# A change to a kernel

A Trainium2 kernel in Tile. Each change is traced through the code before it is run; then its result is given, and at the end why.

## The reference

~~~python
import jax, jax.numpy as jnp
from jax import lax
import numpy as np
D_MODEL = 1024
BATCH = 1
SEQ = 256
DEPTH = 2
N_MIXERS = 2
N_FOX = (DEPTH + 1) // 2
N_HGRN = DEPTH // 2
FOX_HEADS = 16
FOX_HEAD_DIM = D_MODEL // FOX_HEADS
FOX_BLOCK_Q = 128
HGRN_EXPAND = 128
HGRN_HEADS = D_MODEL // HGRN_EXPAND
HGRN_CHUNK = 64
D_FF = ((8 * D_MODEL // 3 + 127) // 128) * 128
N_SUB = 3
EPS = 1e-6
kernel_name = "fox_hgrn2_macaron_adaln_hybrid"
def _normal(k, shape, scale):
    return jax.random.normal(k, shape, jnp.float32) * scale
def setup_inputs(seed: int = 0) -> dict:
    key = jax.random.key(seed)
    ks = jax.random.split(key, 16)
    D, F = D_MODEL, D_FF
    return {
        "x": _normal(ks[0], (BATCH, SEQ, D), 1.0),
        "c": _normal(ks[1], (BATCH, D), 1.0),
        "ada_w": _normal(ks[2], (DEPTH, D, N_SUB * 3 * D), D ** -0.5),
        "ada_b": _normal(ks[3], (DEPTH, N_SUB * 3 * D), 0.02),
        "norm_g": 1.0 + _normal(ks[4], (DEPTH, N_SUB, D), 0.02),
        "ffn_w_up": _normal(ks[5], (DEPTH, 2, D, 2 * F), D ** -0.5),
        "ffn_w_down": _normal(ks[6], (DEPTH, 2, F, D), F ** -0.5),
        "fox_w_in": _normal(ks[7], (N_FOX, D, 4 * D + FOX_HEADS), D ** -0.5),
        "fox_b_f": 2.0 + _normal(ks[8], (N_FOX, FOX_HEADS), 0.5),
        "fox_w_out": _normal(ks[9], (N_FOX, D, D), D ** -0.5),
        "hgrn_w_in": _normal(ks[10], (N_HGRN, D, 4 * D), D ** -0.5),
        "hgrn_norm_g": 1.0 + _normal(ks[11], (N_HGRN, D), 0.02),
        "hgrn_w_out": _normal(ks[12], (N_HGRN, D, D), D ** -0.5),
        "hgrn_lb_logits": _normal(ks[13], (DEPTH, D), 0.5),
        "final_norm_g": 1.0 + _normal(ks[14], (D,), 0.02),
    }
def rms_norm(x, g):
    xf = x.astype(jnp.float32)
    y = xf * lax.rsqrt(jnp.mean(xf * xf, axis=-1, keepdims=True) + EPS)
    return (y * g.astype(jnp.float32)).astype(x.dtype)
def swiglu(h, w_up, w_down):
    a, b = jnp.split(h @ w_up, 2, axis=-1)
    return (jax.nn.silu(a) * b) @ w_down
def fox_attention(h, w_in, b_f, w_out):
    B, S, D = h.shape
    H, Dh, BQ = FOX_HEADS, FOX_HEAD_DIM, FOX_BLOCK_Q
    proj = h @ w_in
    heads = lambda t: t.reshape(B, S, H, Dh).transpose(0, 2, 1, 3)
    q = heads(proj[..., 0:D])
    k = heads(proj[..., D:2 * D])
    v = heads(proj[..., 2 * D:3 * D])
    g = proj[..., 3 * D:4 * D]
    logf = jax.nn.log_sigmoid((proj[..., 4 * D:] + b_f).astype(jnp.float32))
    cum = jnp.cumsum(logf, axis=1).transpose(0, 2, 1)
    nb = S // BQ
    q_blocks = q.reshape(B, H, nb, BQ, Dh).transpose(2, 0, 1, 3, 4)
    c_blocks = cum.reshape(B, H, nb, BQ).transpose(2, 0, 1, 3)
    k_pos = jnp.arange(S)
    scale = Dh ** -0.5
    def block(args):
        qb, cb, start = args
        s = (jnp.einsum('bhqd,bhkd->bhqk', qb, k).astype(jnp.float32) * scale
             + cb[..., None] - cum[:, :, None, :])
        q_pos = start + jnp.arange(BQ)
        s = jnp.where(k_pos[None, :] <= q_pos[:, None], s, -jnp.inf)
        p = jax.nn.softmax(s, axis=-1)
        return jnp.einsum('bhqk,bhkd->bhqd', p.astype(v.dtype), v)
    o = lax.map(block, (q_blocks, c_blocks, jnp.arange(nb) * BQ))
    o = o.transpose(1, 0, 3, 2, 4).reshape(B, S, D)
    o = o * jax.nn.sigmoid(g)
    return o @ w_out
def hgrn2(h, w_in, lb, g_norm, w_out):
    B, S, D = h.shape
    H, K, C = HGRN_HEADS, HGRN_EXPAND, HGRN_CHUNK
    nc = S // C
    proj = (h @ w_in).astype(jnp.float32)
    q = proj[..., 0:D]
    f = lb + (1.0 - lb) * jax.nn.sigmoid(proj[..., D:2 * D])
    v = jax.nn.silu(proj[..., 2 * D:3 * D])
    g = proj[..., 3 * D:4 * D]
    logf = jnp.log(f)
    k = 1.0 - f
    to_chunks = lambda t: t.reshape(B, nc, C, H, K).transpose(1, 0, 3, 2, 4)
    tri = jnp.tril(jnp.ones((C, C), dtype=bool))
    def step(state, inp):
        qc, kc, vc, gc = inp
        G = jnp.cumsum(gc, axis=2)
        o_inter = jnp.einsum('bhtk,bhkv->bhtv', qc * jnp.exp(G), state)
        diff = G[:, :, :, None, :] - G[:, :, None, :, :]
        decay = jnp.exp(jnp.where(tri[:, :, None], diff, -jnp.inf))
        A = jnp.einsum('bhtk,bhsk,bhtsk->bhts', qc, kc, decay)
        o_intra = jnp.einsum('bhts,bhsv->bhtv', A, vc)
        G_last = G[:, :, -1, :]
        state = (jnp.exp(G_last)[..., None] * state
                 + jnp.einsum('bhsk,bhsv->bhkv', kc * jnp.exp(G_last[:, :, None, :] - G), vc))
        return state, o_inter + o_intra
    state0 = jnp.zeros((B, H, K, K), jnp.float32)
    _, o = lax.scan(step, state0, (to_chunks(q), to_chunks(k), to_chunks(v), to_chunks(logf)))
    o = o.transpose(1, 0, 3, 2, 4)
    o = o * lax.rsqrt(jnp.mean(o * o, axis=-1, keepdims=True) + EPS)
    o = o * g_norm.astype(jnp.float32).reshape(H, K)
    o = o.reshape(B, S, D) * jax.nn.silu(g)
    return o.astype(h.dtype) @ w_out
def reference(x, c, ada_w, ada_b, norm_g, ffn_w_up, ffn_w_down, fox_w_in, fox_b_f,
              fox_w_out, hgrn_w_in, hgrn_norm_g, hgrn_w_out, hgrn_lb_logits, final_norm_g):
    B, S, D = x.shape
    cond = jax.nn.silu(c)
    sm = jax.nn.softmax(hgrn_lb_logits.astype(jnp.float32), axis=0)
    lower_bounds = jnp.cumsum(sm, axis=0) - sm[0]
    for i in range(DEPTH):
        mod = (cond @ ada_w[i] + ada_b[i]).reshape(B, N_SUB, 3, 1, D)
        h = rms_norm(x, norm_g[i, 0]) * (1.0 + mod[:, 0, 1]) + mod[:, 0, 0]
        x = x + 0.5 * mod[:, 0, 2] * swiglu(h, ffn_w_up[i, 0], ffn_w_down[i, 0])
        h = rms_norm(x, norm_g[i, 1]) * (1.0 + mod[:, 1, 1]) + mod[:, 1, 0]
        j = i // N_MIXERS
        if i % N_MIXERS == 0:
            y = fox_attention(h, fox_w_in[j], fox_b_f[j], fox_w_out[j])
        else:
            y = hgrn2(h, hgrn_w_in[j], lower_bounds[i], hgrn_norm_g[j], hgrn_w_out[j])
        x = x + mod[:, 1, 2] * y
        h = rms_norm(x, norm_g[i, 2]) * (1.0 + mod[:, 2, 1]) + mod[:, 2, 0]
        x = x + 0.5 * mod[:, 2, 2] * swiglu(h, ffn_w_up[i, 1], ffn_w_down[i, 1])
    return rms_norm(x, final_norm_g)
_drawn_inputs = setup_inputs
def setup_inputs(seed=0):
    import zlib
    import numpy as np
    out = dict(_drawn_inputs(seed))
    spreads = {}
    factors = {}
    for name, (base, spread) in spreads.items():
        noise = np.random.default_rng([zlib.crc32(name.encode()), seed]).standard_normal(out[name].shape)
        drawn = base * np.exp(spread * noise) if base else spread * noise
        out[name] = __import__('jax').numpy.asarray(drawn.astype(out[name].dtype))
    for name, factor in factors.items():
        out[name] = (out[name] * factor).astype(out[name].dtype)
    return out
~~~

## The kernel

This version passes the check below. Parts that the changes do not touch are left out, as marked.

~~~python
import math
from contextlib import ExitStack
import numpy as np
import concourse.bacc as bacc
import concourse.bass as bass
import concourse.tile as tile
from concourse import mybir
from concourse.bass_utils import run_bass_kernel_spmd
F32 = mybir.dt.float32
F32R = mybir.dt.float32r
BF16 = mybir.dt.bfloat16
I32 = mybir.dt.int32
AF = mybir.ActivationFunctionType
ALU = mybir.AluOpType
AX = mybir.AxisListType
P = 128
S = 256
D = 1024
KC = D // P
FF = 2816
NF = FF // P
NSUB = 3
EPS = 1e-6
FH, FD = 16, 64
HH = 8
LEV = [64, 32, 16, 8, 4, 2, 1]
NEG = -1e30
RAW_BUFS = 7
SPLIT_AHEAD = 2
SUM_LAG = 40
FOLD = (4, 4)
H_LAG = 0
HEAD = 4
PE_PARTS = (1,)
HS = S + 2
def shape_constants():
    i = np.arange(P)
    ident = np.eye(P, dtype=np.float32)
    causal = np.where(i[None, :] > i[:, None], np.float32(NEG), np.float32(0)).astype(np.float32)
    lcross = (i[:, None] > i[None, :]).astype(np.float32)
    rcross = (i[:, None] <= i[None, :]).astype(np.float32)
    tl = []
    masks = np.zeros((P, len(LEV), 64), np.int32)
    for li, b in enumerate(LEV):
        T = np.zeros((P, P), np.float32)
        for t in range(P):
            g0 = t // (2 * b) * (2 * b)
            mid = g0 + b
            if t >= mid:
                T[mid:t + 1, t] = 1
            else:
                T[t + 1:mid, t] = 1
        tl.append(T)
        for c in range(64):
            g, r = divmod(c, b)
            masks[g * 2 * b:g * 2 * b + b, li, c] = 1
    sel4 = np.zeros((P, 4), np.float32)
    sel1 = np.zeros((P, 1), np.float32)
    for j in range(4):
        sel4[32 * j, j] = 1
        sel1[32 * j, 0] = 1
    selq = np.zeros((P, 16), np.float32)
    for h in range(16):
        selq[h, h] = -8
        selq[64 + h, h] = -8
    consts = np.concatenate([ident, causal, sel4, selq, sel1], axis=1)
    tmat = np.concatenate([lcross] + tl + [rcross], axis=1)
    return (np.ascontiguousarray(consts), np.ascontiguousarray(tmat),
            np.ascontiguousarray(masks.reshape(P, -1)))
class Trunk:
    def __init__(self, ctx, tc, a, out, subs, final):
# ... lines 72 to 75 left out
        self.subs = subs
        self.final = final
        pool = lambda n, b, **k: ctx.enter_context(tc.tile_pool(name=n, bufs=b, **k))
        self.cp = pool("const", 1)
        self.rawp = pool("raw", RAW_BUFS)
        self.wp = pool("wh", SPLIT_AHEAD + 1)
        self.wk = pool("work", 2)
# ... lines 83 to 89 left out
    def bank(self, name):
        return self.aux.tile([P, 512], F32, tag="aux", name=name)
    def acc(self, name):
        return self.mm.tile([P, 512], F32, tag="mm", name=name)
    def w(self, name):
        return self.wk.tile([P, S], F32, tag="w", name=name, bufs=8)
    def side(self, key, gen, urgent=False):
        self.done.discard(key)
        if urgent:
            self.active.append([self.now, key, gen, True])
        else:
            self.waiting.append((key, gen))
    def advance(self, task):
        try:
            lag = next(task[2])
            task[0] = self.now + lag
        except StopIteration:
            self.active.remove(task)
            self.done.add(task[1])
    def refill(self):
        while self.waiting and sum(not t[3] for t in self.active) < self.max_active:
            key, gen = self.waiting.pop(0)
            self.active.append([self.now, key, gen, False])
    def tick(self, n=1):
        for _ in range(n):
            self.now += 1
            self.pump()
            self.refill()
            for t in list(self.active):
                if t[0] <= self.now:
                    self.advance(t)
# ... lines 121 to 134 left out
    def plan(self):
        items = []
        subs = self.subs
        def ada(n, parts):
            l, s = divmod(n, NSUB)
            return [("ada", (l, s, part, k)) for part in parts for k in range(KC)]
# ... lines 141 to 144 left out
        for pos, n in enumerate(subs):
# ... lines 146 to 170 left out
            extra = []
            if pos == 0:
                assert kind == "ffn"
                for k in range(KC):
                    items += [("adc", (l, s, 1, k)), ("adc", (l, s, 0, k)), ("upk", (f, k))]
                extra = ada(n, (2,))
            take = quota.get(n, 0) if len(subs) == 6 else 24
            must = 0
            if pos + 1 < len(subs):
                l1, s1 = divmod(subs[pos + 1], NSUB)
                must = sum(1 for it in later if it[1][:2] == (l1, s1))
            take = max(take, must)
            extra += later[:take]
            later = later[take:]
# ... lines 185 to 196 left out
        self.items = items
# ... lines 198 to 206 left out
    def wsrc(self, kind, p):
        a = self.a
        r = lambda t: t.rearrange("(k p) f -> p k f", p=P)
        if kind == "ada":
            l, s, part, k = p
            c0 = (s * 3 + part) * D
            return [(None, r(a["ada_w"][l])[:, k:k + 1, c0:c0 + D])], (1, D)
        if kind == "adc":
            l, s, part, k = p
            c0 = (s * 3 + part) * D + k * P
            return [(None, r(a["ada_w"][l])[:, :, c0:c0 + P])], (KC, P)
        if kind == "upk":
            f, k = p
            w = r(a["ffn_w_up"][f // 2, f % 2]).rearrange("p k (u f) -> p k u f", u=2)
            return [(None, w[:, k, :, 0:HEAD * P])], (2, HEAD * P)
        if kind == "up":
            f, j = p
            w = r(a["ffn_w_up"][f // 2, f % 2])
            return [(slice(0, P), w[:, :, j * P:(j + 1) * P]),
                    (slice(P, 2 * P), w[:, :, FF + j * P:FF + (j + 1) * P])], (KC, 256)
        if kind == "down":
            f, m, n, k0, k1 = p
            w = r(a["ffn_w_down"][f // 2, f % 2])
            return [(None, w[:, k0:k1, m * P:(m + n) * P])], (k1 - k0, n * P)
        base = {"foxq": 0, "foxk": D, "foxv": 2 * D, "foxg": 3 * D, "foxf": 4 * D,
                "hgq": 0, "hgf": D, "hgv": 2 * D, "hgg": 3 * D, "foxo": 0, "hgo": 0}[kind]
        src = {"foxo": "fox_w_out", "hgo": "hgrn_w_out"}.get(kind)
        src = src or ("fox_w_in" if kind[:3] == "fox" else "hgrn_w_in")
        w = r(a[src][0])
        if kind == "foxf":
            return [(None, w[:, :, base:base + FH])], (KC, FH)
        if kind in ("foxv", "hgv"):
            h, kh = p
            return [(None, w[:, kh * 4:kh * 4 + 4, base + h * 512:base + h * 512 + 512])], (4, 512)
        j, = p
        return [(None, w[:, :, base + j * 256:base + (j + 1) * 256])], (KC, 256)
    def emit_raw(self):
        i, half = self.raw_at
        kind, p = self.items[i]
        srcs, (k, c) = self.wsrc(kind, p)
        t = self.rawp.tile([P, 1024], F32, tag="raw", name=f"raw{i}_{half}")
        if len(srcs) == 2:
            v = t.rearrange("p (k c) -> p k c", c=P)
            self.nc.sync.dma_start(v, srcs[half][1])
            last = half == 1
        else:
            n = max(1, 1024 // c)
            k0, k1 = half * n, min(k, half * n + n)
            v = t[:, :(k1 - k0) * c].rearrange("p (k c) -> p k c", c=c)
            self.nc.sync.dma_start(v, srcs[0][1][:, k0:k1, :])
            last = k1 == k
        self.raws.setdefault(i, []).append(v)
        self.raw_queue.append((i, half))
        self.raw_at = (i + 1, 0) if last else (i, half + 1)
    def take_raw(self):
        while len(self.raw_queue) < RAW_BUFS and self.raw_at[0] < len(self.items):
            self.emit_raw()
        i, half = self.raw_queue.pop(0)
        return self.raws[i][half]
    def pieces(self, i):
        kind, p = self.items[i]
        k, c = self.wsrc(kind, p)[1]
        if kind == "up":
            return [(slice(0, KC), slice(0, P)), (slice(0, KC), slice(P, 2 * P))]
        n = max(1, 1024 // c)
        return [(slice(k0, min(k, k0 + n)), slice(0, c)) for k0 in range(0, k, n)]
    def split_gen(self, i):
        nc = self.nc
        kind, p = self.items[i]
        if kind == "ada":
            self.ada_step(p, self.take_raw()[:, 0, :])
            yield
            return
        if kind == "adc":
            self.ada_chunk(p, self.take_raw())
            yield
            return
        k, c = self.wsrc(kind, p)[1]
        if kind == "foxf":
            raw = self.take_raw()
            wf = []
            for tag in ("wh", "wl"):
                t = self.wp.tile([P, 2048], F32R, tag=tag, name=f"{tag}{i}")
                nc.gpsimd.memset(t[:, :KC * 80].bitcast(F32), 0.0)
                wf.append(t[:, :KC * 80].rearrange("p (k c) -> p k c", c=80))
            wh, wl = wf
            for o in (0, 64):
                nc.scalar.copy(wh[:, :, o:o + FH], raw)
                nc.vector.tensor_tensor(wl[:, :, o:o + FH], raw, wh[:, :, o:o + FH].bitcast(F32), ALU.subtract)
            self.ready[i] = (kind, wh, wl)
            return
        if kind == "upk":
            raw = self.take_raw().rearrange("p u c -> p (u c)")
            wh, wl = [self.wp.tile([P, 2048], F32R, tag=t, name=f"{t}{i}")[:, :2 * HEAD * P] for t in ("wh", "wl")]
            nc.scalar.copy(wh, raw)
            nc.vector.tensor_tensor(wl, raw, wh.bitcast(F32), ALU.subtract)
            self.ready[i] = (kind, wh, wl)
            return
        t = self.wp.tile([P, 2048], F32R, tag="wh", name=f"wh{i}")
        wh = t[:, :k * c].rearrange("p (k c) -> p k c", c=c)
        tl = self.wp.tile([P, 2048], F32R, tag="wl", name=f"wl{i}")
        wl = tl[:, :k * c].rearrange("p (k c) -> p k c", c=c)
        for ks, cs in self.pieces(i):
            raw = self.take_raw()
            nc.scalar.copy(wh[:, ks, cs], raw)
            nc.vector.tensor_tensor(wl[:, ks, cs], raw, wh[:, ks, cs].bitcast(F32), ALU.subtract)
            yield
        self.ready[i] = (kind, wh, wl)
    def split_step(self):
        if self.splitting is None:
            self.splitting = self.split_gen(self.n_split)
        try:
            next(self.splitting)
        except StopIteration:
            self.splitting = None
            self.n_split += 1
    def step_items(self, n):
        goal = self.n_split + n
        while self.n_split < goal:
            self.split_step()
    def pump(self):
        last = self.main[min(self.mpos + SPLIT_AHEAD, len(self.main) - 1)]
        if self.n_split <= last:
            self.split_step()
    def weights(self, kind):
        self.mpos += 1
        i = self.main[self.mpos]
        while self.n_split <= i:
            self.split_step()
        kd, wh, wl = self.ready.pop(i)
        assert kd == kind, (kd, kind)
        return wh, wl
    def ada_step(self, p, raw):
        nc = self.nc
        l, s, part, k = p
        if k == 0:
            self.ada_acc = self.wk.tile([P, D], F32, tag="adaacc", name=f"adaacc{l}{s}{part}", bufs=1)
            nc.vector.tensor_scalar(self.ada_acc, raw, self.cond[:, k:k + 1], None, ALU.mult)
        else:
            nc.vector.scalar_tensor_tensor(self.ada_acc, raw, self.cond[:, k:k + 1], self.ada_acc, ALU.mult, ALU.add)
        if k == KC - 1:
            self.side(("ada", l, s, part), self.ada_finish(l, s, part, self.ada_acc), True)
    def ada_chunk(self, p, raw):
        nc = self.nc
        l, s, part, k = p
        ps = self.bank("adac")[:, 0:1]
        if part in PE_PARTS:
            for q in range(KC):
                nc.tensor.matmul(ps, raw[:, q, :], self.cond[:, q:q + 1], start=(q == 0), stop=(q == KC - 1),
                                 skip_group_check=True)
        else:
            ac = self.w("adac")[:, :P]
            nc.vector.tensor_scalar(ac, raw[:, 0, :], self.cond[:, 0:1], None, ALU.mult)
            for q in range(1, KC):
                nc.vector.scalar_tensor_tensor(ac, raw[:, q, :], self.cond[:, q:q + 1], ac, ALU.mult, ALU.add)
            nc.tensor.matmul(ps, ac, self.ones[:, 0:1], start=True, stop=True, skip_group_check=True)
        b = l * 72 + (s * 3 + part) * 8 + k
        m = self.head_mod[:, part, k:k + 1]
        nc.vector.tensor_tensor(m, ps, self.adab[:, b:b + 1], ALU.add)
        if part == 1:
            g = (l * 3 + s) * 8 + k
            nc.vector.scalar_tensor_tensor(m, m, 1.0, self.vec[:, g:g + 1], ALU.add, ALU.mult)
    def ada_finish(self, l, s, part, total):
        nc = self.nc
        yield SUM_LAG
        ps = self.bank("adaps")
        quarters = total.rearrange("p (c j w) -> p j c w", j=4, w=32)
        for j in range(4):
            nc.tensor.matmul(ps[32 * j:32 * j + 32, :S], self.ones[:, :32], quarters[:, j],
                             start=True, stop=True, skip_group_check=True)
        yield 4
        tr = self.wk.tile([P, S], F32, tag="adatr", name="adatr", bufs=1)
        nc.vector.transpose(tr, ps[:, :S])
        mod = self.wk.tile([P, 8], F32, tag=f"mod{part}", name=f"mod{l}{s}{part}", bufs=3)
        nc.vector.tensor_tensor(mod, tr.rearrange("p (c i) -> p c i", i=32)[:, :, 0],
                                self.adab[:, l * 72 + (s * 3 + part) * 8:][:, :8], ALU.add)
        self.set_mods(l, s, part, mod)
    def mod(self, l, s, what):
        if (l, s, what) not in self.mods:
            self.drain({("ada", l, s, ("shift", "gs", "gate").index(what))})
        return self.mods[(l, s, what)]
    def set_mods(self, l, s, part, mod):
# ... lines 389 to 391 left out
        elif part == 1:
            gs = self.wk.tile([P, 8], F32, tag="gs", name=f"gs{l}{s}", bufs=3)
# ... lines 394 to 400 left out
    def setup(self):
        nc, cp, a = self.nc, self.cp, self.a
        big = cp.tile([P, 11264], F32, tag="big", name="startbig")
        xt = [big[:, t * D:(t + 1) * D] for t in range(2)]
        xs = [big[:, (2 + t) * D:(3 + t) * D] for t in range(2)]
        xn = big[:, 4 * D:6 * D].rearrange("p (k c) -> p k c", c=S)
        tm = big[:, 6 * D:6 * D + 1152]
        abr = big[:72, 7296:7552].rearrange("p (l c) -> p l c", l=2)
        rows = big[:80, 7552:7680]
        crow = big[:8, 7680:7808]
        self.ident = cp.tile([P, P], F32, name="ident")
        cst = cp.tile([P, 149], F32, name="cst")
        warm = self.w("warm")
        nc.gpsimd.memset(warm[:, 0:1], 0.0)
        nc.scalar.activation(warm[:, 1:2], warm[:, 0:1], AF.Silu)
        nc.sync.dma_start(crow, a["c"].rearrange("b (r p) -> (b r) p", p=P))
# ... lines 417 to 428 left out
        for dst, src in small:
# ... lines 430 to 432 left out
        self.ones = cp.tile([P, P], F32, name="ones")
# ... lines 434 to 437 left out
        self.mhalf = cp.tile([P, 2], F32, name="mhalf")
        nc.gpsimd.memset(self.mhalf, -0.5)
        self.zero = cp.tile([P, S], F32, name="zero")
        nc.gpsimd.memset(self.zero, 0.0)
        self.tm = cp.tile([P, 1152], F32R, name="tm")
        self.identb = cp.tile([P, P], BF16, name="identb")
        self.maskb = cp.tile([P, P], BF16, name="maskb")
        self.hbuf = [cp.tile([P, KC, 2 * HS], F32R, name=f"hbuf{i}") for i in range(2)]
        self.bf = cp.tile([P, 1], F32, name="bf")
        self.lmask = cp.tile([P, len(LEV), 64], I32, name="lmask")
        pv = self.bank("pv")
        nc.tensor.transpose(pv[:, :8], crow, self.ident[:8, :8])
        self.cond = cp.tile([P, 8], F32, name="cond")
        nc.scalar.activation(self.cond, pv[:, :8], AF.Silu)
        self.x = cp.tile([P, KC, S], F32, name="x")
        self.sq = None
        self.fold = None
        self.closing = False
        ms = self.wk.tile([P, 2], F32, tag="rstd", name="rstd")
        for t in range(2):
            nc.scalar.activation(xs[t], xt[t], AF.Square, accum_out=ms[:, t:t + 1])
        nc.vector.tensor_scalar(ms, ms, 1.0 / D, EPS, ALU.mult, ALU.add)
        self.last_pow = nc.gpsimd.tensor_tensor(ms, ms, self.mhalf, ALU.pow).ins
        for t in range(2):
            nc.vector.tensor_scalar(xs[t], xt[t], ms[:, t:t + 1], None, ALU.mult)
        pr = self.bank("pr")
        nc.tensor.transpose(pr[:, :80], rows, self.ident[:80, :80])
        self.vec = cp.tile([P, 80], F32, name="vec")
        nc.vector.tensor_copy(self.vec, pr[:, :80])
        pa = self.bank("pa")
        for l in range(2):
            nc.tensor.transpose(pa[:, l * 72:(l + 1) * 72], abr[:, l, :], self.ident[:72, :72])
        self.adab = cp.tile([P, 144], F32, name="adab")
        nc.vector.tensor_copy(self.adab, pa[:, :144])
        self.head_mod = cp.tile([P, 2, KC], F32, name="headmod")
        def load_x(k):
            px = self.bank("px")
            for i, src in enumerate((xt, xs)):
                for t in range(2):
                    nc.tensor.transpose(px[:, i * S + t * P:i * S + (t + 1) * P], src[t][:, k * P:(k + 1) * P],
                                        self.ident)
            nc.scalar.copy(self.x[:, k, :], px[:, :S])
            nc.vector.tensor_copy(xn[:, k, :], px[:, S:])
        for k in range(2):
            load_x(k)
        self.pf = [self.acc("pf") for _ in range(3)] + [self.bank("pf") for _ in range(HEAD - 3)]
        self.pf = [self.halves(p) for p in self.pf]
        prev = None
        for k in range(KC + 1):
            if k < KC:
                self.step_items(2)
                wk = self.weights("upk")
                if k + 2 < KC:
                    load_x(k + 2)
                u = self.w("u")
                nc.vector.tensor_scalar(u, xn[:, k, :], self.head_mod[:, 1, k:k + 1], self.head_mod[:, 0, k:k + 1],
                                        ALU.mult, ALU.add)
                h = self.hbuf[0][:, k, :]
                v0 = nc.scalar.copy(h[:, :S], u)
                v1 = nc.vector.tensor_tensor(h[:, HS:HS + S], u, h[:, :S].bitcast(F32), ALU.subtract)
                self.last_shift = (v0.ins, v1.ins)
            if prev:
                self.head_products(k - 1, *prev)
            prev = wk
        with self.tc.issue_after(self.last_pow):
            for o in (0, 64):
                nc.gpsimd.memset(self.bf[o:o + 64, :], 0.0)
                nc.gpsimd.dma_start(self.bf[o:o + FH, :], a["fox_b_f"].rearrange("l h -> h l"))
            nc.gpsimd.dma_start(tm, a["tmat"])
            nc.gpsimd.dma_start(self.lmask, a["lmask"].rearrange("p (l c) -> p l c", c=64))
        with self.tc.issue_after(self.last_shift[0]):
            nc.scalar.copy(self.tm, tm)
        with self.tc.issue_after(self.last_shift[1]):
            nc.vector.tensor_copy(self.identb, self.ident)
            nc.vector.tensor_copy(self.maskb, cst[:, 0:P])
    def head_products(self, k, wh, wl):
        for b in range(HEAD):
            for c in range(2):
                o = (c * HEAD + b) * P
                self.mm3(self.pf[b][c], wh[:, o:o + P], wl[:, o:o + P], self.hbuf[0][:, k, :],
                         k == 0 and c == 0, k == KC - 1)
    def lb_setup(self):
        nc, cp = self.nc, self.cp
        lg = self.vec[:, 56:72].rearrange("p (l k) -> p l k", k=8)
        mx = cp.tile([P, 8], F32, name="lbmx")
        nc.vector.tensor_tensor(mx, lg[:, 0], lg[:, 1], ALU.max)
        e = cp.tile([P, 2, 8], F32, name="lbe")
        for l in range(2):
            nc.vector.tensor_tensor(e[:, l], lg[:, l], mx, ALU.subtract)
        nc.scalar.activation(e, e, AF.Exp)
        sm = cp.tile([P, 8], F32, name="lbsm")
        nc.vector.tensor_tensor(sm, e[:, 0], e[:, 1], ALU.add)
        nc.vector.reciprocal(sm, sm)
        self.lb = cp.tile([P, 8], F32, name="lb")
# ... lines 532 to 535 left out
        self.oml = cp.tile([P, 8], F32, name="oml")
        nc.vector.tensor_scalar(self.oml, self.lb, -1.0, 1.0, ALU.mult, ALU.add)
        self.ghalf = cp.tile([P, 8], F32, name="ghalf")
        nc.vector.tensor_scalar(self.ghalf, self.vec[:, 48:56], 0.5, None, ALU.mult)
    def x_ready(self, k):
# ... lines 541 to 549 left out
        if k == 0:
            self.sq = self.wk.tile([P, S], F32, tag="sqacc", name="sqacc", bufs=1)
# ... lines 552 to 559 left out
    def rstd(self):
        nc = self.nc
        ps = self.bank("nps")
        for i, sq in enumerate((self.sq, self.sq_last)):
            for t in range(2):
                nc.tensor.matmul(ps[:, t:t + 1], sq[:, t * P:(t + 1) * P], self.ones[:, 0:1],
                                 start=(i == 0 and t == 0), stop=(i == 1), skip_group_check=True)
        r = self.wk.tile([P, 2], F32, tag="rstd", name="rstd")
        nc.vector.tensor_scalar(r, ps[:, 0:2], 1.0 / D, EPS, ALU.mult, ALU.add)
        self.last_pow = nc.gpsimd.tensor_tensor(r, r, self.mhalf, ALU.pow).ins
        return r
    def spread(self, r):
        nc = self.nc
        rp = self.bank("rb")
        for t in range(2):
            dg = self.wk.tile([P, P], F32, tag="diag", name="diag")
            nc.vector.tensor_scalar(dg, self.ident, r[:, t:t + 1], None, ALU.mult)
            nc.tensor.matmul(rp[:, t * P:(t + 1) * P], self.ones, dg, start=(t == 0), stop=True, skip_group_check=True)
        rb = self.wk.tile([P, S], F32, tag="rbs", name="rbs", bufs=1)
        nc.scalar.copy(rb, rp[:, :S])
        return rb
    def h_chunk(self, k, l, s, dst):
        nc = self.nc
        gs = self.mod(l, s, "gs")
        u = self.w("u")
        nc.vector.scalar_tensor_tensor(u, self.x[:, k, :], gs[:, k:k + 1], self.rb, ALU.mult, ALU.mult)
        self.h_shift(u, k, l, s, dst)
    def h_shift(self, u, k, l, s, dst):
        nc = self.nc
        sh = self.mod(l, s, "shift")
        a = nc.scalar.activation(dst[:, k, :S], u, AF.Identity, bias=sh[:, k:k + 1])
        v = nc.vector.scalar_tensor_tensor(dst[:, k, HS:HS + S], u, sh[:, k:k + 1], dst[:, k, :S].bitcast(F32),
                                           ALU.add, ALU.subtract)
        self.last_shift = (a.ins, v.ins)
    def norm_task(self, l, s, dst):
        yield 5
        with self.tc.high_priority():
            r = self.rstd()
        yield 6
        with self.tc.high_priority():
            self.rb = self.spread(r)
        self.side("h", self.h_task(l, s, dst), True)
    def h_task(self, l, s, dst):
        for k in range(KC):
            yield H_LAG
            with self.tc.high_priority():
                self.h_chunk(k, l, s, dst)
    def mm3(self, ps, wh, wl, hx, first, last):
        nc = self.nc
        n = ps.shape[-1]
        lo = hx.shape[-1] // 2
        nc.tensor.matmul(ps, wh, hx[:, :n], start=first, stop=False, skip_group_check=True)
        nc.tensor.matmul(ps, wh, hx[:, lo:lo + n], start=False, stop=False, skip_group_check=True)
        nc.tensor.matmul(ps, wl, hx[:, :n], start=False, stop=last, skip_group_check=True)
        self.tick()
    def group(self, kinds, src, need):
        ws = [self.weights(kd) for kd in kinds]
        pss = [self.halves(self.acc("pf")) for _ in kinds]
        for k in range(KC):
            need(k)
            for (wh, wl), ps in zip(ws, pss):
                for c in range(2):
                    self.mm3(ps[c], wh[:, k, c * P:(c + 1) * P], wl[:, k, c * P:(c + 1) * P],
                             src[:, k, :], k == 0 and c == 0, k == KC - 1)
        return pss
    def first_group(self, kinds, use):
        self.side("norm", self.norm_task(*self.fold, self.h), True)
        self.fold_group(kinds[:2], 0, use)
        for j, kd in enumerate(kinds[2:]):
            self.fold_group([kd], 2 + j, use)
        self.drain({"h"})
    def fold_group(self, kinds, j, use):
        ws = [self.weights(kd) for kd in kinds]
        pss = [[self.acc("pf")[:, :HS], self.bank("pf")[:, :HS]] for _ in kinds]
        for k in range(KC):
            for (wh, wl), ps in zip(ws, pss):
                for c in range(2):
                    self.mm3(ps[c], wh[:, k, c * P:(c + 1) * P], wl[:, k, c * P:(c + 1) * P],
                             self.ubuf[:, k, :], k == 0, k == KC - 1)
        self.drain({"norm"})
        for i, ps in enumerate(pss):
            use(j + i, *self.unfold(ps))
    def unfold(self, ps):
        nc = self.nc
        t = [self.w("fold") for _ in range(2)]
        sw = self.wk.tile([P, 2], F32, tag="sw", name="sw", bufs=4)
        for c in range(2):
            nc.vector.tensor_tensor(t[c], self.rb, ps[c][:, :S], ALU.mult)
            nc.vector.tensor_copy(sw[:, c:c + 1], ps[c][:, S:S + 1])
        return t, sw
    def shift_cols(self):
        if self.fold:
            sh = self.mod(*self.fold, "shift")
            for j in range(2):
                hi, lo = self.ubuf[:, :, S + j], self.ubuf[:, :, HS + S + j]
                self.nc.scalar.copy(hi, sh)
                self.nc.vector.tensor_tensor(lo, sh, hi.bitcast(F32), ALU.subtract)
    def block(self, kind, src):
        wh, wl = self.weights(kind)
        ps = self.halves(self.acc("pf"))
        for c in range(2):
            for k in range(KC):
                self.mm3(ps[c], wh[:, k, c * P:(c + 1) * P], wl[:, k, c * P:(c + 1) * P],
                         src[:, k, :], k == 0, k == KC - 1)
        return ps
    def halves(self, ps):
        return [ps[:, 0:S], ps[:, S:2 * S]]
    def split_act(self, dst, v):
        nc = self.nc
        nc.scalar.copy(dst[:, :S], v)
        lo = dst.shape[-1] // 2
        nc.vector.tensor_tensor(dst[:, lo:lo + S], v, dst[:, :S].bitcast(F32), ALU.subtract)
    def x_update(self, ps, m, gate):
        nc = self.nc
        with self.tc.high_priority():
            nc.vector.scalar_tensor_tensor(self.x[:, m, :], ps, gate[:, m:m + 1], self.x[:, m, :], ALU.mult, ALU.add)
            self.x_ready(m)
    def open_next(self, n):
        i = self.subs.index(n)
        if i + 1 < len(self.subs):
            nxt = self.subs[i + 1]
            self.fold = divmod(nxt, NSUB)
        else:
            self.fold = None
            self.open_close()
    def out_proj(self, kind, n, need):
        l, s = divmod(n, NSUB)
        self.ubuf, ox = self.h, self.ubuf
        self.h = ox
        self.shift_cols()
        gate = self.mod(l, s, "gate")
        pss = self.group([kind] * 2, ox, need)
        for b in range(4):
            ps = pss[b] if b < 2 else self.block(kind, ox)
            for c in range(2):
                self.x_update(ps[c], 2 * b + c, gate)
    def ffn(self, n):
        nc = self.nc
        l, s = divmod(n, NSUB)
        gx = self.cp.tile([P, NF, 512], F32R, tag="big", name=f"gx{l}{s}")
        def use(j, ps, sw=None):
            sa = self.w("sa")
            g = self.w("g")
            if sw is None:
                nc.scalar.activation(sa, ps[0], AF.Silu)
                nc.vector.tensor_tensor(g, sa, ps[1], ALU.mult)
            else:
                nc.scalar.activation(sa, ps[0], AF.Silu, bias=sw[:, 0:1])
                nc.vector.scalar_tensor_tensor(g, ps[1], sw[:, 1:2], sa, ALU.add, ALU.mult)
            self.split_act(gx[:, j, :], g)
# ... lines 710 to 722 left out
        while m < KC:
# ... lines 724 to 735 left out
            m += w
    def v_token(self, kind, dst, func):
        nc = self.nc
        for h in range(2):
# ... lines 740 to 757 left out
    def fox(self, n):
        nc, wk = self.nc, self.wk
        big = self.cp.tile([P, 11264], F32, tag="big", name="foxbig")
# ... lines 761 to 767 left out
        def apply(j, o):
            og = self.w("og")
            nc.vector.scalar_tensor_tensor(og, sg[:, j, :], 1.0, o, ALU.add, ALU.mult)
            self.split_act(ox[:, j, :], og)
        def use_g(b, ps, sw=None):
            for c in range(2):
                j = 2 * b + c
                if sw is None:
                    nc.scalar.activation(sg[:, j, :], ps[c], AF.Tanh, scale=0.5)
                else:
                    hb = wk.tile([P, 1], F32, tag="hb", name="hb", bufs=4)
                    nc.vector.tensor_scalar(hb, sw[:, c:c + 1], 0.5, None, ALU.mult)
                    nc.scalar.activation(sg[:, j, :], ps[c], AF.Tanh, scale=0.5, bias=hb)
                have_g.add(j)
                if j in have_o:
                    apply(j, so[:, j, :])
# ... lines 784 to 786 left out
        ps = self.acc("pz")
        M = 80
# ... lines 789 to 797 left out
        cum = wk.tile([P, S], F32, tag="cum", name="cum", bufs=1)
# ... lines 799 to 829 left out
    def fox_pair(self, j, q, k, v, so, apply, have_g, have_o):
        nc, wk = self.nc, self.wk
        sm = wk.tile([P, 2, 2], F32, tag="sm", name="sm", bufs=3)
        nm = wk.tile([P, 2, 2], F32, tag="nm", name="nm", bufs=3)
        pp = []
        for e in range(2):
# ... lines 836 to 844 left out
            p = wk.tile([P, 512], F32, tag="mx", name="p", bufs=6)[:, :384]
# ... lines 846 to 854 left out
        for e in range(2):
# ... lines 856 to 858 left out
            t = wk.tile([P, 512], F32, tag="mx", name="pts", bufs=6)[:, :384]
# ... lines 860 to 890 left out
    def hgrn(self, n):
        nc, wk = self.nc, self.wk
        if not hasattr(self, "lb"):
            self.lb_setup()
        big = self.cp.tile([P, 11264], F32, tag="big", name="hgbig")
# ... lines 896 to 898 left out
        kk = reg(2).rearrange("p (k c) -> p k c", c=S)
        q = reg(3).rearrange("p (k c) -> p k c", c=S)
        self.hE = [big[:, 8192 + 1024 * i:][:, :1024].rearrange("p (l c) -> p l c", c=P) for i in range(3)]
        self.hE.append(wk.tile([P, D], F32, tag="wide", name="E3", bufs=1).rearrange("p (l c) -> p l c", c=P))
        ox = self.ubuf
        def use_f(b, ps, sw=None):
            for c in range(2):
# ... lines 906 to 910 left out
                else:
                    nb = wk.tile([P, 1], F32, tag="hb", name="hb", bufs=4)
# ... lines 913 to 923 left out
        def use_q(b, ps):
            for c in range(2):
                h = 2 * b + c
                nc.scalar.copy(q[:, h, :], ps[c])
                self.side(h, self.hgrn_head(h, q, kk, f, v))
        def use_g(b, ps):
            for c in range(2):
                h = 2 * b + c
                self.drain({h})
                pc = ps[c]
                t = self.w("gt")
                nc.scalar.activation(t, pc, AF.Tanh, scale=0.5)
                nc.vector.scalar_tensor_tensor(t, t, 1.0, pc, ALU.add, ALU.mult)
                o = self.w("ho")
                nc.vector.scalar_tensor_tensor(o, t, self.ghalf[:, h:h + 1], q[:, h, :], ALU.mult, ALU.mult)
                self.split_act(ox[:, h, :], o)
# ... lines 940 to 950 left out
    def hgrn_head(self, h, qs, kk, lf, v):
        nc, wk = self.nc, self.wk
# ... lines 953 to 956 left out
        lt = wk.tile([P, 512], F32R, tag="mx", name="lt", bufs=6).rearrange("p (j s) -> p j s", j=2)
# ... lines 958 to 960 left out
        E = [self.hE[(2 * h + t) % 4] for t in range(2)]
# ... lines 962 to 981 left out
        at = wk.tile([P, 512], F32, tag="mx", name="at", bufs=6)
# ... lines 983 to 1010 left out
        ms = wk.tile([P, 2], F32, tag="hms", name="hms")
# ... lines 1012 to 1023 left out
    def open_close(self):
        self.closing = True
        self.y = [self.wk.tile([P, D], F32, tag=t, name=f"y_{t}", bufs=1) for t in ("adaacc", "wide")]
    def y_task(self, k):
        nc = self.nc
        u = self.x[:, k, :]
        if self.final:
            u = self.w("uf")
            nc.scalar.activation(u, self.x[:, k, :], AF.Copy, scale=self.vec[:, 72 + k:73 + k])
        yield 6
        ps = self.bank("fin")
        for t in range(2):
            nc.tensor.transpose(ps[:, t * P:(t + 1) * P], u[:, t * P:(t + 1) * P], self.ident)
        for t in range(2):
            nc.scalar.copy(self.y[t][:, k * P:(k + 1) * P], ps[:, t * P:(t + 1) * P])
# ... lines 1039 to 1051 left out
    def run(self):
        self.setup()
        self.h, self.ubuf = self.hbuf
        for n in self.subs:
            l, s = divmod(n, NSUB)
            if s != 1:
                self.ffn(n)
            elif l == 0:
                self.fox(n)
            else:
                self.hgrn(n)
        self.finish()
_INS = ["x", "c", "ada_w", "ada_b", "norm_g", "ffn_w_up", "ffn_w_down", "fox_w_in", "fox_b_f", "fox_w_out",
        "hgrn_w_in", "hgrn_norm_g", "hgrn_w_out", "hgrn_lb_logits", "final_norm_g"]
def build(inputs, subs=(0, 1, 2, 3, 4, 5), final=True):
    nc = bacc.Bacc("TRN2", target_bir_lowering=False, num_devices=1)
    arrays, args = {}, {}
    consts, tmat, lmask = shape_constants()
    every = {n: np.ascontiguousarray(inputs[n]) for n in _INS}
    every.update(consts=consts, tmat=tmat, lmask=lmask)
    for name, arr in every.items():
        arrays[f"in_{name}_dram"] = arr
        args[name] = nc.dram_tensor(f"in_{name}_dram", arr.shape, mybir.dt.from_np(arr.dtype),
                                    kind="ExternalInput").ap()
    out = nc.dram_tensor("out_0_dram", (1, S, D), F32, kind="ExternalOutput").ap()
# ... lines 1077 to 1080 left out
def kernel(**inputs):
    nc, arrays = build(inputs)
    r = run_bass_kernel_spmd(nc, [arrays], core_ids=[0])
    return r.results[0]["out_0_dram"]
~~~

## The check

Each version is built for the chip and then run in the instruction-level simulator with its race detector on. The run must end, and the outputs must be finite and agree with the reference within bounds. A version can fail by a data race, a semaphore race, a deadlock, NaN or inf, wrong values, a read of memory that it has not written, or a refusal by the build. The simulator fills memory that was never written with NaN and refuses most reads of bytes that still belong to an earlier tile. Tile gives a tile its slot at its first write; tiles of one tag take their slots in the order in which the code first writes them, while other ready work may be reordered; a deadlock over slots is found when the kernel is built.

## Change 1, to the kernel above

~~~diff
--- before.py
+++ after.py
@@ -31,7 +31,8 @@
 FOLD = (4, 4)
 H_LAG = 0
 HEAD = 4
-PE_PARTS = (1,)
+QW = 256
+NPE = 2
 HS = S + 2
 def shape_constants():
     i = np.arange(P)
@@ -171,8 +172,8 @@
             extra = []
             if pos == 0:
                 assert kind == "ffn"
-                for k in range(KC):
-                    items += [("adc", (l, s, 1, k)), ("adc", (l, s, 0, k)), ("upk", (f, k))]
+                for q in range(D // QW):
+                    items += [("adc", (l, s, q)), ("upk", (f, q))]
                 extra = ada(n, (2,))
             take = quota.get(n, 0) if len(subs) == 6 else 24
             must = 0
@@ -212,13 +213,15 @@
             c0 = (s * 3 + part) * D
             return [(None, r(a["ada_w"][l])[:, k:k + 1, c0:c0 + D])], (1, D)
         if kind == "adc":
-            l, s, part, k = p
-            c0 = (s * 3 + part) * D + k * P
-            return [(None, r(a["ada_w"][l])[:, :, c0:c0 + P])], (KC, P)
+            l, s, q = p
+            c0 = s * 3 * D
+            w = r(a["ada_w"][l])[:, :, c0:c0 + 2 * D].rearrange("p k (u f) -> p k u f", u=2)
+            return [(None, w[:, :, :, q * QW:(q + 1) * QW])], (KC, 2 * QW)
         if kind == "upk":
-            f, k = p
+            f, q = p
             w = r(a["ffn_w_up"][f // 2, f % 2]).rearrange("p k (u f) -> p k u f", u=2)
-            return [(None, w[:, k, :, 0:HEAD * P])], (2, HEAD * P)
+            n = QW // P
+            return [(None, w[:, q * n:(q + 1) * n, :, 0:HEAD * P])], (n, 2 * HEAD * P)
         if kind == "up":
             f, j = p
             w = r(a["ffn_w_up"][f // 2, f % 2])
@@ -253,7 +256,11 @@
             n = max(1, 1024 // c)
             k0, k1 = half * n, min(k, half * n + n)
             v = t[:, :(k1 - k0) * c].rearrange("p (k c) -> p k c", c=c)
-            self.nc.sync.dma_start(v, srcs[0][1][:, k0:k1, :])
+            if kind in ("adc", "upk"):
+                for kk in range(k0, k1):
+                    self.nc.sync.dma_start(v[:, kk - k0, :].rearrange("p (u f) -> p u f", u=2), srcs[0][1][:, kk])
+            else:
+                self.nc.sync.dma_start(v, srcs[0][1][:, k0:k1, :])
             last = k1 == k
         self.raws.setdefault(i, []).append(v)
         self.raw_queue.append((i, half))
@@ -278,8 +285,7 @@
             yield
             return
         if kind == "adc":
-            self.ada_chunk(p, self.take_raw())
-            yield
+            yield from self.ada_chunk(p)
             return
         k, c = self.wsrc(kind, p)[1]
         if kind == "foxf":
@@ -296,10 +302,13 @@
             self.ready[i] = (kind, wh, wl)
             return
         if kind == "upk":
-            raw = self.take_raw().rearrange("p u c -> p (u c)")
-            wh, wl = [self.wp.tile([P, 2048], F32R, tag=t, name=f"{t}{i}")[:, :2 * HEAD * P] for t in ("wh", "wl")]
-            nc.scalar.copy(wh, raw)
-            nc.vector.tensor_tensor(wl, raw, wh.bitcast(F32), ALU.subtract)
+            wh, wl = [self.wp.tile([P, 2048], F32R, tag=t, name=f"{t}{i}")[:, :2 * HEAD * QW]
+                      .rearrange("p (k c) -> p k c", c=2 * HEAD * P) for t in ("wh", "wl")]
+            for k in range(QW // P):
+                raw = self.take_raw()[:, 0, :]
+                nc.scalar.copy(wh[:, k], raw)
+                nc.vector.tensor_tensor(wl[:, k], raw, wh[:, k].bitcast(F32), ALU.subtract)
+                yield
             self.ready[i] = (kind, wh, wl)
             return
         t = self.wp.tile([P, 2048], F32R, tag="wh", name=f"wh{i}")
@@ -346,26 +355,42 @@
             nc.vector.scalar_tensor_tensor(self.ada_acc, raw, self.cond[:, k:k + 1], self.ada_acc, ALU.mult, ALU.add)
         if k == KC - 1:
             self.side(("ada", l, s, part), self.ada_finish(l, s, part, self.ada_acc), True)
-    def ada_chunk(self, p, raw):
-        nc = self.nc
-        l, s, part, k = p
-        ps = self.bank("adac")[:, 0:1]
-        if part in PE_PARTS:
-            for q in range(KC):
-                nc.tensor.matmul(ps, raw[:, q, :], self.cond[:, q:q + 1], start=(q == 0), stop=(q == KC - 1),
-                                 skip_group_check=True)
-        else:
-            ac = self.w("adac")[:, :P]
-            nc.vector.tensor_scalar(ac, raw[:, 0, :], self.cond[:, 0:1], None, ALU.mult)
-            for q in range(1, KC):
-                nc.vector.scalar_tensor_tensor(ac, raw[:, q, :], self.cond[:, q:q + 1], ac, ALU.mult, ALU.add)
-            nc.tensor.matmul(ps, ac, self.ones[:, 0:1], start=True, stop=True, skip_group_check=True)
-        b = l * 72 + (s * 3 + part) * 8 + k
-        m = self.head_mod[:, part, k:k + 1]
-        nc.vector.tensor_tensor(m, ps, self.adab[:, b:b + 1], ALU.add)
-        if part == 1:
-            g = (l * 3 + s) * 8 + k
-            nc.vector.scalar_tensor_tensor(m, m, 1.0, self.vec[:, g:g + 1], ALU.add, ALU.mult)
+    def ada_chunk(self, p):
+        nc = self.nc
+        l, s, q = p
+        n = QW // P
+        ac = self.wk.tile([P, 512], F32, tag="mx", name=f"adc{q}", bufs=6)[:, :2 * QW]
+        ps = self.bank("adac")
+        first = True
+        for c in range(KC // 2):
+            raw = self.take_raw()
+            for i in range(2):
+                k = 2 * c + i
+                if k < NPE:
+                    for o in range(2 * n):
+                        nc.tensor.matmul(ps[:, o:o + 1], raw[:, i, o * P:(o + 1) * P], self.cond[:, k:k + 1],
+                                         start=first, stop=False, skip_group_check=True)
+                        first = False
+                elif k == NPE:
+                    nc.vector.tensor_scalar(ac, raw[:, i, :], self.cond[:, k:k + 1], None, ALU.mult)
+                else:
+                    nc.vector.scalar_tensor_tensor(ac, raw[:, i, :], self.cond[:, k:k + 1], ac, ALU.mult, ALU.add)
+            yield
+        self.head_acc = (ac, ps)
+    def head_mods(self, l, s, q):
+        nc = self.nc
+        n = QW // P
+        ac, ps = self.head_acc
+        for o in range(2 * n):
+            nc.tensor.matmul(ps[:, o:o + 1], ac[:, o * P:(o + 1) * P], self.ones[:, 0:1],
+                             start=(NPE == 0 and o == 0), stop=True, skip_group_check=True)
+        for part in (1, 0):
+            b = l * 72 + (s * 3 + part) * 8 + q * n
+            m = self.head_mod[:, part, q * n:(q + 1) * n]
+            nc.vector.tensor_tensor(m, ps[:, part * n:(part + 1) * n], self.adab[:, b:b + n], ALU.add)
+            if part == 1:
+                g = (l * 3 + s) * 8 + q * n
+                nc.vector.scalar_tensor_tensor(m, m, 1.0, self.vec[:, g:g + n], ALU.add, ALU.mult)
     def ada_finish(self, l, s, part, total):
         nc = self.nc
         yield SUM_LAG
@@ -404,7 +429,6 @@
         xt = [big[:, t * D:(t + 1) * D] for t in range(2)]
         xs = [big[:, (2 + t) * D:(3 + t) * D] for t in range(2)]
         xn = big[:, 4 * D:6 * D].rearrange("p (k c) -> p k c", c=S)
-        tm = big[:, 6 * D:6 * D + 1152]
         abr = big[:72, 7296:7552].rearrange("p (l c) -> p l c", l=2)
         rows = big[:80, 7552:7680]
         crow = big[:8, 7680:7808]
@@ -458,6 +482,7 @@
             nc.scalar.activation(xs[t], xt[t], AF.Square, accum_out=ms[:, t:t + 1])
         nc.vector.tensor_scalar(ms, ms, 1.0 / D, EPS, ALU.mult, ALU.add)
         self.last_pow = nc.gpsimd.tensor_tensor(ms, ms, self.mhalf, ALU.pow).ins
+        self.load_x(xt, self.x)
         for t in range(2):
             nc.vector.tensor_scalar(xs[t], xt[t], ms[:, t:t + 1], None, ALU.mult)
         pr = self.bank("pr")
@@ -470,46 +495,49 @@
         self.adab = cp.tile([P, 144], F32, name="adab")
         nc.vector.tensor_copy(self.adab, pa[:, :144])
         self.head_mod = cp.tile([P, 2, KC], F32, name="headmod")
-        def load_x(k):
-            px = self.bank("px")
-            for i, src in enumerate((xt, xs)):
-                for t in range(2):
-                    nc.tensor.transpose(px[:, i * S + t * P:i * S + (t + 1) * P], src[t][:, k * P:(k + 1) * P],
-                                        self.ident)
-            nc.scalar.copy(self.x[:, k, :], px[:, :S])
-            nc.vector.tensor_copy(xn[:, k, :], px[:, S:])
-        for k in range(2):
-            load_x(k)
+        self.load_x(xs, xn)
         self.pf = [self.acc("pf") for _ in range(3)] + [self.bank("pf") for _ in range(HEAD - 3)]
         self.pf = [self.halves(p) for p in self.pf]
-        prev = None
-        for k in range(KC + 1):
-            if k < KC:
-                self.step_items(2)
-                wk = self.weights("upk")
-                if k + 2 < KC:
-                    load_x(k + 2)
+        l, s = divmod(self.subs[0], NSUB)
+        n = QW // P
+        todo = []
+        for q in range(D // QW):
+            self.step_items(1)
+            wh, wl = self.weights("upk")
+            for t in todo[:-1]:
+                self.head_products(*t)
+            self.head_mods(l, s, q)
+            for k in range(q * n, (q + 1) * n):
                 u = self.w("u")
-                nc.vector.tensor_scalar(u, xn[:, k, :], self.head_mod[:, 1, k:k + 1], self.head_mod[:, 0, k:k + 1],
-                                        ALU.mult, ALU.add)
+                nc.scalar.activation(u, xn[:, k, :], AF.Identity, scale=self.head_mod[:, 1, k:k + 1],
+                                     bias=self.head_mod[:, 0, k:k + 1])
                 h = self.hbuf[0][:, k, :]
                 v0 = nc.scalar.copy(h[:, :S], u)
                 v1 = nc.vector.tensor_tensor(h[:, HS:HS + S], u, h[:, :S].bitcast(F32), ALU.subtract)
                 self.last_shift = (v0.ins, v1.ins)
-            if prev:
-                self.head_products(k - 1, *prev)
-            prev = wk
+            for t in todo[-1:]:
+                self.head_products(*t)
+            todo = [(q * n + i, wh[:, i], wl[:, i]) for i in range(n)]
+        for t in todo:
+            self.head_products(*t)
         with self.tc.issue_after(self.last_pow):
             for o in (0, 64):
                 nc.gpsimd.memset(self.bf[o:o + 64, :], 0.0)
                 nc.gpsimd.dma_start(self.bf[o:o + FH, :], a["fox_b_f"].rearrange("l h -> h l"))
-            nc.gpsimd.dma_start(tm, a["tmat"])
+        with self.tc.issue_after(self.last_shift[1]):
+            nc.gpsimd.dma_start(self.tm, a["tmat"])
             nc.gpsimd.dma_start(self.lmask, a["lmask"].rearrange("p (l c) -> p l c", c=64))
-        with self.tc.issue_after(self.last_shift[0]):
-            nc.scalar.copy(self.tm, tm)
         with self.tc.issue_after(self.last_shift[1]):
             nc.vector.tensor_copy(self.identb, self.ident)
             nc.vector.tensor_copy(self.maskb, cst[:, 0:P])
+    def load_x(self, src, dst):
+        nc = self.nc
+        for k in range(0, KC, 2):
+            px = self.bank("px")
+            for i in range(4):
+                nc.tensor.transpose(px[:, i * P:(i + 1) * P], src[i % 2][:, (k + i // 2) * P:(k + i // 2 + 1) * P],
+                                    self.ident)
+            nc.scalar.copy(dst[:, k:k + 2, :].rearrange("p k c -> p (k c)"), px)
     def head_products(self, k, wh, wl):
         for b in range(HEAD):
             for c in range(2):
@@ -520,7 +548,8 @@
         nc, cp = self.nc, self.cp
         lg = self.vec[:, 56:72].rearrange("p (l k) -> p l k", k=8)
         mx = cp.tile([P, 8], F32, name="lbmx")
-        nc.vector.tensor_tensor(mx, lg[:, 0], lg[:, 1], ALU.max)
+        with self.tc.issue_after(self.last_shift[1]):
+            nc.vector.tensor_tensor(mx, lg[:, 0], lg[:, 1], ALU.max)
         e = cp.tile([P, 2, 8], F32, name="lbe")
         for l in range(2):
             nc.vector.tensor_tensor(e[:, l], lg[:, l], mx, ALU.subtract)
~~~

### Trace

1. Hunks in order.
- Constants: `PE_PARTS` goes; `QW = 256`, `NPE = 2` come in.
- `plan`: the head items become 4 × (`adc`, `upk`), indices 0 to 7.
- `wsrc`: `adc` has shape (8, 512) and `upk` has shape (2, 1024).
- `emit_raw`: one sync DMA per `kk` into a `raw` tile.
- `split_gen`: `adc` becomes a multi-step generator; `upk` takes two raws into `wh`/`wl`.
- `ada_chunk`/`head_mods`: an `mx` tile `ac`, an `aux` bank `ps`, and one attribute `self.head_acc`; they write `head_mod`.
- `setup`: the `tm` view of `big` is removed; `load_x` runs twice; the head loop runs over `q`; `u` moves to ScalarE; `self.tm` is loaded by a GpSimd DMA.
- `load_x`: four transposes per `aux` bank and one ScalarE copy.
- `lb_setup`: an `issue_after` edge on VectorE.

2. Left out and not guessed at: the sizes of `mm` and `aux`, the building of `self.main`, the items after index 7, `drain`, and setup lines 417 to 437.

3. Do the raw shapes agree? For `adc`, `c = 512` and `n = 2`, so halves 0..3 cover `kk` (0,1) to (6,7), and `last` holds at half 3. `ada_chunk` calls `take_raw` `KC // 2 = 4` times. Each DMA moves [128, 2, 256] to [128, 2, 256], fp32 to fp32. For `upk`, `c = 1024` and `n = 1`: two halves, two `take_raw` calls. The slice `:2 * HEAD * QW` is 2048, the full tile, viewed as [2, 1024]. `head_products` reaches offset (4+3)·128 = 896, ending at 1024. Counts and bounds match.

4. Is the column mapping right? `c0 = s * 3 * D`; `u = 0` is part 0 (shift) and `u = 1` is part 1 (scale). `ps[:, 0:2]` holds shift chunks 2q and 2q+1, and `ps[:, 2:4]` holds the scale chunks. `ps[:, part * n:(part + 1) * n]` reads these; `b` and `g` are offset by `q * n`. The mapping is right provided `ps` belongs to the same `q`.

5. Do the four columns in one bank accumulate properly? The Trainium skill, "PSUM — Partial Sum Buffer", states that a first matmul clears the written-bits of the whole bank on the quadrants it writes, and that later matmuls without the flag overwrite where the bit is clear and add where it is set. At k=0, o=0 has `start=True` on 128 partitions, and o=1..3 overwrite. At k=1 all four add. `head_mods` has `start=(NPE == 0 and o == 0)`, which is False, so it adds the column sums of `ac` (k=2..7). One call per bank gives the full sum; a second call adds `ac` again.

6. Which `head_acc` does `head_mods(l, s, q)` see? The only writer is `self.head_acc = (ac, ps)` at the end of `ada_chunk`. `mm3` ends in `self.tick()`, and `tick` calls `self.pump()`, which runs `split_step` while `n_split <= self.main[mpos + 2]`. `head_products` makes 4 × 2 = 8 `mm3` calls, so 8 pumps. An `adc` item takes 5 steps: four yields, then the step that sets `head_acc`. A `upk` item takes 3 steps. `weights("upk")` asserts the kind, so four consecutive entries of `main` are items 1, 3, 5, 7.
- q=0: `step_items(1)` finishes adc0, `weights` finishes upk0, `n_split = 2`. `todo` is empty, so there is no tick. `head_mods(0)` reads adc0, which is correct.
- q=1: adc1 finishes and upk1 finishes, `n_split = 4`. `todo[:-1]` runs `head_products(0)` with `last = 7`. Pumps 1 to 5 run adc2 to its end, so `head_acc` becomes adc2's pair. Pumps 6 to 8 finish upk2, `n_split = 6`. `head_mods(1)` then reads adc2 and writes chunks 2 and 3 from weight columns 512..767 instead of 256..511. After that `head_products(1)` pumps adc3 (5 steps) and upk3 (3 steps), `n_split = 8`.
- q=2: no `adc` item remains. `head_mods(2)` reads adc3, so chunks 4 and 5 get the sums meant for 6 and 7.
- q=3: `head_mods(3)` reads adc3 again. By step 5 the bank now holds the k=0,1 part plus twice the k=2..7 part.
The old `ada_chunk` took its chunk index from the item `p` and wrote `head_mod` itself, so running ahead did no harm. That link is now gone. Shift and scale for six of the eight chunks of the first FFN input are wrong by order one, at trace time and on every schedule. The values stay finite.

7. Does the misuse fail earlier as a stale or unwritten read? adc2's `ac` is fully written (k=2 by `tensor_scalar`, then k=3..7) before `head_mods(1)` is traced. adc3's tiles stay live until their last traced accessor at q=3, since release follows all accessors. adc1's tiles are written and never read. The q=3 matmuls follow the q=2 VectorE reads of the same tile, a write-after-read that Tile orders. No such read arises.

8. Can slots deadlock? `wh` and `wl` have 3 slots each. upk3 needs upk0's slot, freed by products 0 and 1, which need only `hbuf` chunks 0 and 1 from q=0. The next weight item needs upk1's slot (chunks 2, 3, traced at q=1). The one after needs upk2's slot (chunks 4, 5, traced at q=2). Each `step_items(1)` adds one item, and `pump` stops at `mpos + 2`, so nothing traced before chunks 6 and 7 asks for upk3's slot. In `aux`, one `pf` bank stays held and each `adac` bank's last use is traced before the next one's first write, fewer live banks than the old `px` and `adac` mix. `mx` has 6 slots for 4 tiles. No cycle appears in the printed lines.

9. `load_x`: column `i * P` equals `(i // 2) * S + (i % 2) * P`. For k=0, i=3 this is chunk 1, token tile 1, columns 384..511; for k=6, i=3 it is chunk 7. All 512 columns are written before the single ScalarE copy. The first call follows the allocation of `self.x` and reads `xt`; the second follows the scaling of `xs`. Both destinations are contiguous over two chunks.

10. `u` on ScalarE: `Identity(scale * in + bias)` with [128,1] SBUF pointers equals the old mult-then-add. Its ScalarE neighbour `copy(h[:, :S], u)` reads it under Tile's dependency on `u`.

11. `self.tm` is F32R and its source is fp32 DRAM. The Trainium skill, "DMA: Bandwidth & Descriptors", says a float32r destination always casts and that casting needs the GpSimd queue; the DMA is `nc.gpsimd.dma_start`, so it is legal. The removed ScalarE copy takes away only an ordering edge, and readers of `self.tm` now depend on the DMA. `issue_after` on a VectorE instruction adds no edge to GpSimd work, which affects timing only. In `lb_setup` the edge points to an earlier-traced VectorE instruction that does not need `mx`, so it cannot close a cycle.

12. Weighing. No printed line points to a build refusal, a deadlock, a race or an unwritten read. The overwritten `head_acc` of step 6 is certain and corrupts the first sublayer's modulation, which feeds the residual stream. The run should end with finite outputs far outside the bounds.

Verdict before the run: it gives wrong values (chance of passing: 4 in 100).

### Result

The version gave wrong values.

~~~text
output 0 (1, 256, 1024): relative error 4.117e-01 (under 2e-2 is asked for); farthest at (0, 255, 118): -1.0357258319854736 for 2.2640109062194824
~~~

## Trying a fix

Step 6 names the fault: `head_mods` for q = 1 to 3 reads a later item's `head_acc`. The relative error of 4.117e-01 against 2e-2, at token 255, column 118, fits that wrong modulation. A repair can keep one pair per `q`, retrieved by `q`.

~~~diff
--- before.py
+++ after.py
@@ -377,9 +377,9 @@
                     nc.vector.scalar_tensor_tensor(ac, raw[:, i, :], self.cond[:, k:k + 1], ac, ALU.mult, ALU.add)
             yield
-        self.head_acc = (ac, ps)
+        self.head_acc[q] = (ac, ps)
     def head_mods(self, l, s, q):
         nc = self.nc
         n = QW // P
-        ac, ps = self.head_acc
+        ac, ps = self.head_acc.pop(q)
         for o in range(2 * n):
             nc.tensor.matmul(ps[:, o:o + 1], ac[:, o * P:(o + 1) * P], self.ones[:, 0:1],
@@ -496,4 +496,5 @@
         nc.vector.tensor_copy(self.adab, pa[:, :144])
         self.head_mod = cp.tile([P, 2, KC], F32, name="headmod")
+        self.head_acc = {}
         self.load_x(xs, xn)
         self.pf = [self.acc("pf") for _ in range(3)] + [self.bank("pf") for _ in range(HEAD - 3)]
~~~

Each `adc` item now stores its pair under its own `q`, and `head_mods` takes each once, so running ahead cannot change the sums. The new risk is slots: in program order, before `head_mods(1)` the banks of adc1 and adc2 are both live beside one `pf` bank in `aux`. Its size is not printed, but likely suffices. The four `mx` tiles fit six slots. Chance of passing: 88 in 100.

The patched version passed the check.

The pass confirms the keyed pair, in the simulator; the patched version was not run on a chip. It cures the fault and keeps the change: `pump` still runs `adc` items ahead. The cause is off in one place: "for q = 1 to 3 reads a later item's `head_acc`" holds for q = 1 and 2; at q = 3 it is the item's own pair, used twice. The forecast guessed at the size of `aux`, which sufficed.

## Why change 1 failed

The rule comes from the kernel's Python: an attribute holds only its last assignment, and `pump` may run the producer ahead of its consumer. Before the change `ada_chunk` took `k` from its item and wrote `head_mod` itself, so running ahead was harmless. The wrong operands are fixed in the built program, so a chip would compute wrong values too.

The trace in hindsight. Step 6 decided it; its counts hold: 8 pumps per `head_products`, 5 steps per `adc`, 3 per `upk`. It rests on `self.main`, whose building is left out, inferred from the assert in `weights`.

Step 8 holds for the failing version in "each `adac` bank's last use is traced before the next one's first write". In the patched version it does not: the bank of q=2 is written before `head_mods` reads that of q=1. Step 8's "fewer live banks than the old `px` and `adac` mix" is not borne out: in program order the printed lines of both versions hold at most one `px` or `adac` bank at a time beside the `pf` bank. The pool size is left out, so whether the banks fit was a guess. The pass of the patched version settles, for the simulator only, the doubts on deadlock, stale reads and the casting DMA into `self.tm`.

To carry over. When a change splits a generator's work into a producer and a later consumer joined by one attribute, count how far `tick` and `pump` advance the producer between the two calls. Check that the consumer gets the tiles of its own index.
